# A change to a kernel

A Trainium2 kernel in Tile for eight cores. Each change is traced through the code before it is run; then its result is given, and at the end why.

## The inputs

From the reference program:

~~~python
D_MODEL = 1024
BATCH = 1
SEQ = 256
DEPTH = 2
N_MIXERS = 2
N_NSA_LAYERS = (DEPTH + 1) // 2
N_HG_LAYERS = DEPTH // 2
EPS = 1e-6
ROPE_THETA = 10000.0
NSA_HEADS = 16
NSA_KV_GROUPS = 4
NSA_HPG = NSA_HEADS // NSA_KV_GROUPS
NSA_HEAD_DIM = D_MODEL // NSA_HEADS
NSA_Q_W = NSA_HEADS * NSA_HEAD_DIM
NSA_KV_W = NSA_KV_GROUPS * NSA_HEAD_DIM
NSA_IN = 2 * NSA_Q_W + 6 * NSA_KV_W + 3 * NSA_HEADS
CMP_BLOCK = 32
CMP_STRIDE = 16
CMP_HIDDEN = 4 * NSA_HEAD_DIM
SEL_BLOCK = 64
SEL_TOPK = 16
WINDOW = 512
NSA_QBLOCK = 128
HG_EXPAND = 128
HG_HEADS = D_MODEL // HG_EXPAND
HG_KDIM = HG_EXPAND
HG_VDIM = D_MODEL // HG_HEADS
HG_K_W = HG_HEADS * HG_KDIM
HG_V_W = HG_HEADS * HG_VDIM
HG_IN = 2 * HG_K_W + 2 * HG_V_W
HG_CHUNK = 64
kernel_name = "nsa_hgrn2_interleaved_hybrid"
_drawn_inputs = setup_float32
def setup_float32(seed: int = 0) -> dict:
    key = jax.random.key(0)
    ks = jax.random.split(key, 16)
    nrm = lambda k, shape: jax.random.normal(k, shape, jnp.float32)
    w = lambda k, shape, fan_in: nrm(k, shape) * fan_in ** -0.5
    hd = NSA_HEAD_DIM
    return {
        "x": nrm(ks[0], (BATCH, SEQ, D_MODEL)),
        "norm_w": 1.0 + 0.01 * nrm(ks[1], (DEPTH, D_MODEL)),
        "nsa_w_in": w(ks[2], (N_NSA_LAYERS, D_MODEL, NSA_IN), D_MODEL),
        "nsa_pe_k": 0.02 * nrm(ks[3], (N_NSA_LAYERS, CMP_BLOCK, hd)),
        "nsa_pe_v": 0.02 * nrm(ks[4], (N_NSA_LAYERS, CMP_BLOCK, hd)),
        "nsa_wk1": w(ks[5], (N_NSA_LAYERS, CMP_BLOCK * hd, CMP_HIDDEN), CMP_BLOCK * hd),
        "nsa_wk2": w(ks[6], (N_NSA_LAYERS, CMP_HIDDEN, hd), CMP_HIDDEN),
        "nsa_wv1": w(ks[7], (N_NSA_LAYERS, CMP_BLOCK * hd, CMP_HIDDEN), CMP_BLOCK * hd),
        "nsa_wv2": w(ks[8], (N_NSA_LAYERS, CMP_HIDDEN, hd), CMP_HIDDEN),
        "nsa_w_out": w(ks[9], (N_NSA_LAYERS, NSA_Q_W, D_MODEL), NSA_Q_W),
        "hg_w_in": w(ks[10], (N_HG_LAYERS, D_MODEL, HG_IN), D_MODEL),
        "hg_lb_logits": 0.5 * nrm(ks[11], (DEPTH, HG_K_W)),
        "hg_norm": 1.0 + 0.01 * nrm(ks[12], (N_HG_LAYERS, HG_V_W)),
        "hg_w_out": w(ks[13], (N_HG_LAYERS, HG_V_W, D_MODEL), HG_V_W),
        "final_norm": 1.0 + 0.01 * nrm(ks[14], (D_MODEL,)),
    }
def setup_float32(seed=0):
    import zlib
    import numpy as np
    out = dict(_drawn_inputs(seed))
    spreads = {}
    factors = {'norm_w': 6.819,
     'nsa_pe_k': 8.0,
     'nsa_pe_v': 32.893,
     'hg_norm': 60.462,
     'final_norm': 33.144}
    for name, (base, spread) in spreads.items():
        noise = np.random.default_rng([zlib.crc32(name.encode()), seed]).standard_normal(out[name].shape)
        drawn = base * np.exp(spread * noise) if base else spread * noise
        out[name] = __import__('jax').numpy.asarray(drawn.astype(out[name].dtype))
    for name, factor in factors.items():
        out[name] = (out[name] * factor).astype(out[name].dtype)
    return out
def setup_inputs():
    return {k: jnp.asarray(v).astype(jnp.bfloat16) for k, v in setup_float32(0).items()}
~~~

## The kernel

This version passes the check below. Parts that the changes do not touch are left out, as marked.

~~~python
import numpy as np
import ml_dtypes
import concourse.bass as bass
from concourse import mybir
AF = mybir.ActivationFunctionType
ALU = mybir.AluOpType
AX = mybir.AxisListType
BF = mybir.dt.bfloat16
F32 = mybir.dt.float32
ET = mybir.EngineType
G8 = [list(range(8))]
NEG = -1.0e30
DBG = None
def input_shard_spec():
    return {}
def _consts():
    p = np.arange(128)
    c = {}
# ... lines 19 to 25 stand in the diff
    cos = np.concatenate([np.cos(ang), np.cos(ang)], 1)
    sin = np.concatenate([-np.sin(ang), np.sin(ang)], 1)
    rt = np.zeros((128, 2, 2, 64))
    for tau in range(2):
        rt[:, tau, 0] = cos[128 * tau : 128 * tau + 128]
        rt[:, tau, 1] = sin[128 * tau : 128 * tau + 128]
    n = np.arange(16)
# ... lines 33 to 43 stand in the diff
            for b in range(16):
                tok = 16 * b + 2 * j + par
                sel[j, tok % 128, tok // 128, par * 16 + b] = 1.0
    c["S"] = sel.reshape(1024, 64).astype(ml_dtypes.bfloat16)
    sumsel = (p[:, None] % 16 == n[None, :]).astype(np.float32)
    vm = np.zeros((128, 2))
    for r in range(32):
        vm[r, r // 16] = 1.0
    M = np.zeros((2, 128, 8, 128))
    D = np.zeros((2, 128, 8, 128))
    for tau in range(2):
# ... lines 55 to 66 left out
    assert np.array_equal(M[0, :, 1:], M[1, :, 1:]) and np.array_equal(D[0, :, 1:], D[1, :, 1:])
    fm = np.zeros((128, 5, 32))
# ... lines 69 to 85 left out
def _body(tc, ins, outs):
    nc = tc.nc
    C = _consts()
    dA = nc.inline_tensor(C["A"], name="cst_a")
    dF = nc.inline_tensor(C["F"], name="cst_f")
    dS = nc.inline_tensor(C["S"], name="cst_s")
    dH = nc.inline_tensor(C["H"], name="cst_h")
    dB = nc.inline_tensor(C["B"], name="cst_b")
    NF = C["F"].shape[1]
    NH = C["H"].shape[1]
# ... lines 96 to 99 left out
    sy = nc.sync
# ... lines 101 to 104 left out
    pid = nc.sync.partition_id()
    grp = pid // 2
    def dbg(name, ap):
        if DBG is not None:
            DBG.append(name)
            d = nc.dram_tensor("dbg_" + name, list(ap.shape), ap.dtype, kind="ExternalOutput")
            nc.scalar.dma_start(out=d[tuple(slice(None) for _ in ap.shape)], in_=ap)
    with tc.sbuf_pool(name="sb", bufs=1) as sb, tc.tile_pool(name="ps", bufs=1, space=bass.MemoryType.PSUM) as ps:
        def T(name, shape, dt=BF):
            return sb.tile(list(shape), dt, name=name, tag=name)
        def P(bank, name, shape, dt=F32):
# ... lines 116 to 122 stand in the diff
        act.dma_start(out=xn[:, 1, :], in_=x[0, 128:256, :])
        vec = T("vec", [16, 128])
# ... lines 125 to 145 stand in the diff
        for i, nm_ in enumerate(("nsa_pe_k", "nsa_pe_v")):
            sy.dma_start(
                out=pev[2 * i : 2 * i + 2, :],
                in_=ins[nm_][0].rearrange("c d -> (c d)").rearrange("(a r) -> a r", a=2)[:, bass.ds(pid * 128, 128)],
            )
        wkc = T("wkc", [128, 8, 512])
        sy.dma_start(out=wkc[:, 0:4, :], in_=Wk[:, 0:4, 1024:1536])
        sy.dma_start(out=wkc[:, 4:8, :], in_=Wk[:, 4:8, 1024:1536])
        w1 = T("w1", [128, 2, 2, 256])
        for kv, nm_ in enumerate(("nsa_wk1", "nsa_wv1")):
            sy.dma_start(
# ... lines 157 to 165 stand in the diff
        for kv, nm_ in enumerate(("nsa_wk2", "nsa_wv2")):
            sy.dma_start(out=w2[:, kv, :, :], in_=ins[nm_][0].rearrange("(a p) f -> p a f", p=128))
        cB = T("cB", [128, 18])
        sy.dma_start(out=cB[:], in_=dB[:, :])
        sumsel = cB[:, 0:16]
        xs = T("xs", [128, 256])
        for j in range(4):
            sy.dma_start(out=xs[32 * j : 32 * j + 32, :], in_=x[0, bass.ds(pid * 32, 32), 256 * j : 256 * j + 256])
        lbl = T("lbl", [128, 2, 128])
        gnb = T("gnb", [128, 128])
# ... lines 176 to 182 stand in the diff
            bulk.append(sy.dma_start(out=wo[:, k : k + 2, :], in_=wov[:, k : k + 2, :]))
        whg = T("whg", [128, 4, 8, 128])
        WHv = WH[0].rearrange("(k p) c -> p k c", p=128)
        def load_whg(i, off):
            return sy.dma_start(out=whg[:, i, :, :], in_=WHv[:, :, bass.ds(pid * 128 + off, 128)])
# ... lines 188 to 190 left out
        ld_ch = sy.dma_start(out=cH[:], in_=dH[:, :])
# ... lines 192 to 197 left out
        sy.dma_start(out=gnb[:], in_=ins["hg_norm"][0:1, bass.ds(pid * 128, 128)].to_broadcast([128, 128]))
        for j in range(4):
            sy.dma_start(
                out=fnb[32 * j : 32 * j + 32, :],
                in_=ins["final_norm"][256 * j : 256 * j + 256].unsqueeze(0).to_broadcast([32, 256]),
# ... lines 203 to 206 left out
        for k in range(0, 8, 2):
            wh_loads.append(sy.dma_start(out=wh[:, k : k + 2, :], in_=whv[:, k : k + 2, :]))
        epsb = T("epsb", [128, 1], F32)
        pool.memset(epsb[:], 1e-6)
        zer = T("zer", [128, 512])
        dve.memset(zer[:], 0.0)
        identf = T("identf", [128, 128], F32)
        pool.tensor_copy(identf[:], ident)
# ... lines 215 to 221 stand in the diff
        Dx = T("Dx", [128, 8, 128])
        pool.memset(Dx[:], 0.0)
        pool.tensor_copy(Dx[:, 0, :], ident)
        for l in range(1, 8):
            m = 128 >> l
            pool.tensor_copy(
                Dx[:, l, :].rearrange("p (n two m) -> p n two m", two=2, m=m)[:, :, 0, :],
                ident.rearrange("p (n two m) -> p n two m", two=2, m=m)[:, :, 0, :],
            )
        wjunk = P("H", "wjunk", [128, 512])
        def warm(n, bank=None):
            for _ in range(n):
# ... lines 234 to 246 stand in the diff
        dve.tensor_copy(vT[:], vps[:])
        ss0 = T("ss0", [128, 2], F32)
# ... lines 249 to 270 stand in the diff
                        qkp[tau][:],
                        lhsT=h[:, k, 128 * tau : 128 * tau + 128],
                        rhs=wqk[:, k, :, :].rearrange("p a c -> p (a c)"),
# ... lines 274 to 283 stand in the diff
                r0[:, tau : tau + 1],
# ... lines 285 to 296 stand in the diff
        qkT = T("qkT", [128, 3, 2, 128], F32)
        for tau in range(2):
            src = qkp[tau][:].rearrange("p (a d) -> p a d", a=4)
            dve.tensor_tensor(qc[:, tau, :, :], src, rr[:, tau, 0, :].unsqueeze(1).to_broadcast([128, 4, 64]), ALU.mult)
            for hf in range(2):
                dve.tensor_tensor(
                    qs[:, tau, :, 32 * hf : 32 * hf + 32],
                    src[:, :, 32 - 32 * hf : 64 - 32 * hf],
                    rr[:, tau, 1, 32 * hf : 32 * hf + 32].unsqueeze(1).to_broadcast([128, 4, 32]),
                    ALU.mult,
                )
# ... lines 308 to 318 stand in the diff
        gw = T("gw", [128, 2, 3, 2], F32)
        pr = T("pr", [128, 2, 2, 3, 128])
        def scores(tau):
            nk = 128 * (tau + 1)
            banks = [P("CA"[tau], f"s{tau}0", [128, 2, nk]), P("DB"[tau], f"s{tau}1", [128, 2, nk])]
            if tau == 1:
                for b in range(2):
                    for h in range(2):
                        hp = slice(64 * h, 64 * h + 64)
                        pe.matmul(
                            banks[h][:, b, 0:128], lhsT=qkT[hp, 0, 1, :], rhs=qkT[hp, 1 + b, 0, :], start=True, stop=True,
                            skip_group_check=True,
                        )
            for h in range(2):
                pe.matmul(
                    banks[h][:, :, nk - 128 : nk],
                    lhsT=ident,
                    rhs=causal.unsqueeze(1).to_broadcast([128, 2, 128]),
                    start=True,
                    stop=False,
                    skip_group_check=True,
                )
            for b in range(2):
                for h in range(2):
                    hp = slice(64 * h, 64 * h + 64)
                    pe.matmul(
                        banks[h][:, b, nk - 128 : nk], lhsT=qkT[hp, 0, tau, :], rhs=qkT[hp, 1 + b, tau, :], start=False, stop=True,
                        skip_group_check=True,
                    )
            for h in range(2):
                dve.tensor_reduce(mx[:, tau, h, :], banks[h][:], axis=AX.X, op=ALU.max)
                dve.tensor_scalar(nm[:, tau, h, :], mx[:, tau, h, :], -0.125, None, ALU.mult)
                for b in range(2):
                    dst = pr[:, b, h, 0, :] if tau == 0 else pr[:, b, h, 1:3, :].rearrange("p a k -> p (a k)")
                    act.activation(
                        dst,
                        banks[h][:, b, :],
                        AF.Exp,
                        scale=0.125,
# ... lines 358 to 411 stand in the diff
        szp = T("szp", [128, 2, 128])
        for tau in range(2):
            for k in range(8):
# ... lines 415 to 421 stand in the diff
            pool.tensor_copy(gw[:, tau, :, :], ez[:, tau, 128:134].rearrange("p (h b) -> p b h", b=3))
        ptp0 = P("C", "ptp0", [128, 4, 128], BF)
        pt0 = T("pt0", [128, 4, 128])
        pt1 = T("pt1", [128, 8, 128])
        for h in range(2):
            for b in range(2):
                pe.transpose(ptp0[:, 2 * h + b, :], pr[:, b, h, 0, :], ident)
        dve.tensor_copy(pt0[:], ptp0[:])
        for h in range(2):
            ptp1 = P("DA"[h], f"ptp1{h}", [128, 4, 128], BF)
            for b in range(2):
# ... lines 433 to 511 stand in the diff
        ogp = P("B", "ogp", [128, 256])
        for tau in range(2):
            for bs in (slice(1, 3), slice(0, 1)):
                dve.reciprocal(cf[:, tau, bs, :], ls[:, tau, bs, :])
                dve.tensor_tensor(cf[:, tau, bs, :], cf[:, tau, bs, :], gw[:, tau, bs, :], ALU.mult)
                nb = bs.stop - bs.start
                for b in range(bs.start, bs.stop):
                    (dve if b == 0 else pool).tensor_tensor(
                        szc[:, tau, b, :, :],
                        szp[:, tau, :].rearrange("p (h d) -> p h d", h=2),
                        cf[:, tau, b, :].unsqueeze(2).to_broadcast([128, 2, 64]),
                        ALU.mult,
                    )
        for tau in range(2):
            op_ = P("EF"[tau], f"op{tau}", [128, 3, 2, 64])
            for b in range(2):
                for h in range(2):
                    ap = op_[:, 1 + b, h, :]
                    if tau == 0:
                        pe.matmul(ap, lhsT=pt0[:, 2 * h + b, :], rhs=vsb[:, 0, b, :], start=True, stop=True, skip_group_check=True)
                    else:
                        for a in range(2):
                            pe.matmul(
                                ap, lhsT=pt1[:, 4 * h + 2 * b + a, :], rhs=vsb[:, a, b, :], start=a == 0, stop=a == 1,
                                skip_group_check=True,
# ... lines 537 to 542 left out
        for tau in range(2):
            for b in range(3):
                pe.matmul(
# ... lines 546 to 550 left out
                    skip_group_check=True,
# ... lines 552 to 556 left out
        with tc.collective(replica_groups=G8, shared_outs=[ogr[:]], sems=1) as cc:
            (recv,) = cc.sems
            inc = cc.remote_dma_broadcast_einops(ogr[:], ogT[:], remote_sem=recv, rearrange="R p S t -> S p R t")
            cc.wait_inc(recv, inc, acquire=[ogr[:]])
        def out_proj(bank, name, src, w, warmn):
            warm(warmn)
            y = P(bank, name, [128, 256])
            for r in range(8):
                for j in range(4):
                    pe.matmul(
                        y[32 * j : 32 * j + 32, :],
                        lhsT=src[:, r, :],
# ... lines 569 to 571 left out
                        skip_group_check=True,
                    )
            return y
        def row_rstd(name, bank, src, n):
            junk = T("junk_" + name, [128, 256], F32)
            ss = T("ss_" + name, [128, 1], F32)
            act.activation(junk[:], src, AF.Square, accum_out=ss[:])
            sp = P(bank, "sp_" + name, [128, 1])
            pe.matmul(sp[:], lhsT=pat[:], rhs=ss[:], start=True, stop=True)
            ln = T("ln_" + name, [128, 1], F32)
            act.activation(ln[:], sp[:], AF.Ln, scale=1.0 / n, bias=epsb[:])
            r = T("r_" + name, [128, 1], F32)
            act.activation(r[:], ln[:], AF.Exp, scale=-0.5)
            return r
        y1 = out_proj("A", "y1", ogr, wo, 5)
# ... lines 587 to 598 stand in the diff
            h1Ts[:],
            hTp[:].rearrange("p c (j t) -> p c j t", j=4),
# ... lines 601 to 616 stand in the diff
                (inst.ins if hasattr(inst, "ins") else inst).name,
                mybir.DependencyInfo(mybir.DependencyClass.Sync, mybir.DependencyReason.DATA),
                reason="load after the exchange",
            )
        gate(bulk[0], h1e)
# ... lines 622 to 624 left out
        dve.tensor_tensor(dl[:], lbl[:, 0, :], lbl[:, 1, :], ALU.subtract)
        dve.tensor_scalar(dl[:], dl[:], 40.0, -40.0, ALU.min, ALU.max)
        dle = T("dle", [128, 128], F32)
        act.activation(dle[:], dl[:], AF.Exp)
        act.activation(dle[:], dle[:], AF.Ln, bias=1.0)
        lb = T("lb", [128, 128], F32)
        act.activation(lb[:], dle[:], AF.Exp, scale=-1.0)
        lnb = T("lnb", [128, 128], F32)
        dve.tensor_tensor(lnb[:], dl[:], dle[:], ALU.subtract)
        halT = T("halT", [128, 8, 8, 32])
        for j in range(4):
            dst = halT[:, 2 * j : 2 * j + 2, :, :]
            src = hal[:, :, :, j, :].rearrange("p r c t -> p c r t")
            if j < 3:
                dve.tensor_copy(dst, src)
            else:
                for c2 in range(2):
                    act.copy(dst[:, c2], src[:, c2])
        def hT(k, tau):
            return halT[:, k, 4 * tau : 4 * tau + 4, :].rearrange("p r t -> p (r t)")
        warm(10)
        fp = [P("A", "fp0", [128, 128]), P("B", "fp1", [128, 128])]
# ... lines 647 to 655 stand in the diff
                for k in range(8):
                    pe.matmul(izp[:, tau, :, :], lhsT=hT(k, tau), rhs=whg[:, 2:4, k, :], start=k == 0, stop=k == 7)
        fc = T("fc", [128, 2, 128], F32)
        fe = T("fe", [128, 2, 128], F32)
        fL = T("fL", [128, 2, 128], F32)
        t2 = T("t2", [128, 2, 128], F32)
        L2 = T("L2", [128, 2, 128], F32)
        u = T("u", [128, 2, 128], F32)
# ... lines 664 to 670 stand in the diff
            act.activation(L2[:, tau, :], t2[:, tau, :], AF.Ln, bias=1.0)
# ... lines 672 to 695 stand in the diff
                if tau == 1 and half == 0:
                    pe.matmul(xp[:, 0, :], lhsT=lgf[:, 1, :], rhs=M1, start=True, stop=True, skip_group_check=True)
                    pe.matmul(xp[:, 1:4, :], lhsT=lgf[:, 1, :], rhs=Mx[:, 1:4, :], start=True, stop=False, skip_group_check=True)
                    pe.matmul(xp[:, 1:4, :], lhsT=lnk[:, 1, :], rhs=Dx[:, 1:4, :], start=False, stop=True, skip_group_check=True)
                else:
# ... lines 701 to 706 stand in the diff
        xd = P("G", "xd", [128, 2, 128])
        for tau in range(2):
# ... lines 709 to 716 stand in the diff
        warm(2)
        ac = P("C", "ac", [128, 3, 128])
        pe.matmul(ac[:, 2, :], lhsT=E[:, 0, 0, :], rhs=Q[:, 1, 0, :], start=True, stop=True, skip_group_check=True)
        pe.matmul(ac[:, 0:2, :], lhsT=zer[:, 0:128], rhs=zer[:, 0:256], start=True, stop=False, skip_group_check=True)
        acs = T("acs", [128, 3, 128])
        for tau in range(2):
            for li, m in ((1, 64), (2, 32), (3, 16)):
                for s0 in range(0, 128, 2 * m):
                    pe.matmul(
                        ac[s0 : s0 + m, tau, s0 + m : s0 + 2 * m],
                        lhsT=E[:, tau, li, s0 : s0 + m],
# ... lines 728 to 730 left out
                        skip_group_check=True,
                    )
        act.copy(acs[:], ac[:])
# ... lines 734 to 742 left out
        for tau in range(2):
# ... lines 744 to 755 left out
        for tau in range(2):
# ... lines 757 to 766 left out
        for tau in range(2):
# ... lines 768 to 773 left out
        with tc.collective(replica_groups=G8, shared_outs=[o2r[:]], sems=1) as cc:
            (recv,) = cc.sems
            inc = cc.remote_dma_broadcast_einops(o2r[:], o2T[:], remote_sem=recv, rearrange="R p S t -> S p R t")
            cc.wait_inc(recv, inc, acquire=[o2r[:]])
# ... lines 778 to 784 left out
        with tc.collective(replica_groups=G8, shared_outs=[oal[:]], sems=1) as cc:
            (recv,) = cc.sems
            inc = cc.remote_dma_broadcast_einops(oal[:], ob[:], remote_sem=recv, repeat="R p f -> S p R f")
            cc.wait_inc(recv, inc, acquire=[oal[:]])
# ... lines 789 to 791 left out
~~~

## The check

Each version is built for the chip and then run in the instruction-level simulator with its race detector on. The run must end, and the outputs must be finite and agree with the reference within bounds. A version can fail by a data race, a semaphore race, a deadlock, NaN or inf, wrong values, a read of memory that it has not written, or a refusal by the build. The simulator fills memory that was never written with NaN and refuses most reads of bytes that still belong to an earlier tile. Tile gives a tile its slot at its first write; tiles of one tag take their slots in the order in which the code first writes them, while other ready work may be reordered; a deadlock over slots is found when the kernel is built.

## Change 1, to the kernel above

~~~diff
--- before.py
+++ after.py
@@ -19,7 +19,12 @@
     ident = np.eye(128)
     causal = np.where(p[None, :] <= p[:, None], 0.0, NEG)
     pat = (p[:, None] % 32 == p[None, :] % 32) * 1.0
-    c["A"] = np.concatenate([ident, causal, pat], 1).astype(ml_dtypes.bfloat16)
+    cm = np.zeros((128, 2, 2, 16))
+    for tau in range(2):
+        tt = 128 * tau + p
+        n = np.arange(16)
+        cm[:, tau] = np.where((16 * n[None, :] + 31 <= tt[:, None]) & (n[None, :] < 15), 0.0, NEG)[:, None, :]
+    c["A"] = np.concatenate([ident, causal, pat, cm.reshape(128, 64)], 1).astype(ml_dtypes.bfloat16)
     inv = 10000.0 ** (-np.arange(32) / 32.0)
     t = np.arange(256)
     ang = t[:, None] * inv[None, :]
@@ -33,11 +38,7 @@
     angc = (16.0 * n + 31)[None, :] * inv[:, None]
     cc = np.tile(np.cos(angc), (4, 1))
     sc = np.concatenate([-np.sin(angc), np.sin(angc)] * 2, 0)
-    cm = np.zeros((128, 2, 16))
-    for tau in range(2):
-        tt = 128 * tau + p
-        cm[:, tau] = np.where((16 * n[None, :] + 31 <= tt[:, None]) & (n[None, :] < 15), 0.0, NEG)
-    c["F"] = np.concatenate([rt.reshape(128, -1), cc, sc, cm.reshape(128, -1)], 1).astype(np.float32)
+    c["F"] = np.concatenate([rt.reshape(128, -1), cc, sc, (p[:, None] // 32 == np.arange(4)[None, :]) * 1.0], 1).astype(np.float32)
     sel = np.zeros((8, 128, 2, 32))
     for j in range(8):
         for par in range(2):
@@ -116,7 +117,7 @@
             return ps.tile(list(shape), dt, name=name, tag="bank" + bank)
         xn = T("xn", [128, 2, 1024])
         act.dma_start(out=xn[:, 0, :], in_=x[0, 0:128, :])
-        cA = T("cA", [128, 384])
+        cA = T("cA", [128, 448])
         act.dma_start(out=cA[:], in_=dA[:, :])
         ident = cA[:, 0:128]
         causal = cA[:, 128:256]
@@ -125,21 +126,6 @@
         act.dma_start(out=vec[:], in_=ins["norm_w"][:, :].rearrange("l (k p) -> (l k) p", p=128))
         act.preload_act_table_set("natural_log_exp_and_others")
         Wk = W[0].rearrange("(k p) c -> p k c", p=128)
-        wqk = T("wqk", [128, 8, 4, 64])
-        wks = Wk
-        for kh in range(2):
-            ks_ = slice(4 * kh, 4 * kh + 4)
-            sy.dma_start(
-                out=wqk[:, ks_, 0:2, :].rearrange("p k a c -> p k (a c)"), in_=Wk[:, ks_, bass.ds(pid * 128, 128)]
-            )
-            for b in range(2):
-                sy.dma_start(out=wqk[:, ks_, 2 + b, :], in_=Wk[:, ks_, bass.ds(grp * 64 + 1536 + 512 * b, 64)])
-        cF = T("cF", [128, NF], F32)
-        sy.dma_start(out=cF[:], in_=dF[:, :])
-        rope = cF[:, 0:256].rearrange("p (t a d) -> p t a d", t=2, a=2)
-        cosc = cF[:, 256:272]
-        sinc = cF[:, 272:288]
-        cmask = cF[:, 288:320].rearrange("p (t n) -> p t n", t=2)
         selt = T("selt", [128, 2, 32])
         sy.dma_start(out=selt[:].rearrange("p a b -> p (a b)"), in_=dS[bass.ds(pid * 128, 128), :])
         pev = T("pev", [4, 128])
@@ -157,9 +143,24 @@
                 out=w1[:, kv, :, :],
                 in_=ins[nm_][0].rearrange("(a r) f -> r a f", a=2)[bass.ds(pid * 128, 128), :, :],
             )
+        wqk = T("wqk", [128, 8, 4, 64])
+        for kh in range(2):
+            ks_ = slice(4 * kh, 4 * kh + 4)
+            sy.dma_start(
+                out=wqk[:, ks_, 0:2, :].rearrange("p k a c -> p k (a c)"), in_=Wk[:, ks_, bass.ds(pid * 128, 128)]
+            )
+            for b in range(2):
+                sy.dma_start(out=wqk[:, ks_, 2 + b, :], in_=Wk[:, ks_, bass.ds(grp * 64 + 1536 + 512 * b, 64)])
+        cF = T("cF", [128, NF], F32)
+        sy.dma_start(out=cF[:], in_=dF[:, :])
+        rope = cF[:, 0:256].rearrange("p (t a d) -> p t a d", t=2, a=2)
+        cosc = cF[:, 256:272]
+        sinc = cF[:, 272:288]
+        rmask = cF[:, 288:292]
+        bulk = []
         wvz = T("wvz", [128, 8, 262])
         for b in range(2):
-            sy.dma_start(out=wvz[:, :, 64 * b : 64 * b + 64], in_=Wk[:, :, bass.ds(grp * 64 + 1792 + 512 * b, 64)])
+            bulk.append(sy.dma_start(out=wvz[:, :, 64 * b : 64 * b + 64], in_=Wk[:, :, bass.ds(grp * 64 + 1792 + 512 * b, 64)]))
         sy.dma_start(out=wvz[:, :, 128:256], in_=Wk[:, :, bass.ds(pid * 128 + 2608, 128)])
         sy.dma_start(out=wvz[:, :, 256:262], in_=Wk[:, :, bass.ds(pid * 6 + 2560, 6)])
         w2 = T("w2", [128, 2, 2, 64])
@@ -176,7 +177,6 @@
         fnb = T("fnb", [128, 256])
         for l in range(2):
             sy.dma_start(out=lbl[:, l, :], in_=ins["hg_lb_logits"][l : l + 1, bass.ds(pid * 128, 128)].to_broadcast([128, 128]))
-        bulk = []
         wo = T("wo", [128, 8, 1024])
         wov = ins["nsa_w_out"][0].rearrange("(k p) c -> p k c", p=128)
         for k in range(0, 8, 2):
@@ -215,7 +215,7 @@
         pat = T("pat", [128, 128], F32)
         pool.tensor_copy(pat[:], cA[:, 256:384])
         vbd = T("vbd", [32, 2, 64])
-        kbd = T("kbd", [128, 2, 16], F32)
+        kbd = T("kbd", [128, 2, 2, 16], F32)
         pool.memset(kbd[:], 0.0)
         klr = T("klr", [128, 2, 2, 4, 2, 16])
         pool.memset(klr[:], 0.0)
@@ -234,13 +234,12 @@
                 pe.matmul(wjunk[:], lhsT=zer[:, 0:128], rhs=zer[:], start=True, stop=True)
         warm(7)
         xT = [P("ABEF"[i], f"xT{i}", [128, 2, 256], BF) for i in range(4)]
-        xr = T("xr", [128, 8, 256])
         hi = T("hi", [128, 8, 256])
         lo = T("lo", [128, 8, 256])
         vps = P("G", "vps", [128, 16], BF)
         for tau in range(2):
             for k in range(8):
-                pe.transpose(xT[k // 2][:, k % 2, 128 * tau : 128 * tau + 128], xn[:, tau, 128 * k : 128 * k + 128], ident)
+                pe.transpose(xT[k % 4][:, k // 4, 128 * tau : 128 * tau + 128], xn[:, tau, 128 * k : 128 * k + 128], ident)
             if tau == 0:
                 pe.transpose(vps[:], vec[:], ident[0:16, 0:16])
         vT = T("vT", [128, 16], F32)
@@ -249,22 +248,55 @@
         sq = T("sq", [128, 2, 1024])
         act.activation(sq[:, 0, :], xn[:, 0, :], AF.Square, accum_out=ss0[:, 0:1])
         dve.scalar_tensor_tensor(sq[:, 1, :], xn[:, 1, :], 1.0, xn[:, 1, :], ALU.mult, ALU.mult, accum_out=ss0[:, 1:2])
-        for i in range(4):
-            act.copy(xr[:, 2 * i : 2 * i + 2, :], xT[i][:])
-            for k in (2 * i, 2 * i + 1):
-                if k < 4:
-                    pool.tensor_scalar(hi[:, k, :], xr[:, k, :], vT[:, k : k + 1], None, ALU.mult)
-                else:
-                    dve.tensor_scalar(hi[:, k, :], xr[:, k, :], vT[:, k : k + 1], None, ALU.mult)
-                dve.scalar_tensor_tensor(lo[:, k, :], xr[:, k, :], vT[:, k : k + 1], hi[:, k, :], ALU.mult, ALU.subtract)
         ms0 = T("ms0", [128, 2], F32)
         r0 = T("r0", [128, 2], F32)
         nr0 = T("nr0", [128, 2], F32)
         act.activation(ms0[:], ss0[:], AF.Ln, scale=1.0 / 1024, bias=epsb[:])
         act.activation(r0[:], ms0[:], AF.Exp, scale=-0.5)
         act.activation(nr0[:], r0[:], AF.Copy, scale=-1.0)
+        with tc.high_priority():
+            selr = T("selr", [128, 2, 32])
+            for tau in range(2):
+                dve.tensor_scalar(selr[:, tau, :], selt[:, tau, :], r0[:, tau : tau + 1], None, ALU.mult)
+            hsp = P("G", "hsp", [128, 8, 32])
+            for k in range(8):
+                for tau in range(2):
+                    pe.matmul(hsp[:, k, :], lhsT=xn[:, tau, 128 * k : 128 * k + 128], rhs=selr[:, tau, :], start=tau == 0, stop=tau == 1)
+            hs = T("hs", [128, 8, 32])
+            dve.tensor_tensor(hs[:], hsp[:], vT[:, 0:8].unsqueeze(2).to_broadcast([128, 8, 32]), ALU.mult)
+            pvp = P("C", "pvp", [128, 4], BF)
+            pe.transpose(pvp[:], pev[:], ident[0:4, 0:4])
+            peT = T("peT", [128, 4], F32)
+            dve.tensor_copy(peT[:], pvp[:])
+            kcp = P("G", "kcp", [128, 2, 2, 2, 16])
+            for kv in range(2):
+                for gp in range(2):
+                    for k in range(8):
+                        pe.matmul(
+                            kcp[:, kv, gp, :, :].rearrange("p a b -> p (a b)"),
+                            lhsT=wkc[:, k, 256 * kv + 128 * gp : 256 * kv + 128 * gp + 128],
+                            rhs=hs[:, k, :],
+                            start=k == 0,
+                            stop=k == 7,
+                        )
+            kcs = T("kcs", [128, 2, 2, 2, 16])
+            act.copy(kcs[:], kcp[:])
+            klr6 = klr[:].rearrange("p a v (gp g2) u b -> p a (v gp) g2 u b", g2=2)
+            for par in range(2):
+                for g2 in range(2):
+                    for a in range(2):
+                        src = kcs[64 * g2 : 64 * g2 + 64, :, :, par, a:16].rearrange("p v gp b -> p (v gp) b")
+                        src = src.unsqueeze(2).to_broadcast([64, 4, 2, 16 - a])
+                        dst = klr6[64 * par : 64 * par + 64, a, :, g2, :, 0 : 16 - a]
+                        (pool if (g2, a) == (1, 1) else dve).tensor_copy(dst, src)
+            peb = T("peb", [128, 4, 128])
+            pool.tensor_copy(peb[:], peT[:].unsqueeze(2).to_broadcast([128, 4, 128]))
+        for k in range(8):
+            src = xT[k % 4][:, k // 4, :]
+            act.activation(hi[:, k, :], src, AF.Copy, scale=vT[:, k : k + 1])
+            dve.scalar_tensor_tensor(lo[:, k, :], src, vT[:, k : k + 1], hi[:, k, :], ALU.mult, ALU.subtract)
         qkp = [P("C", "qkp0", [128, 256]), P("D", "qkp1", [128, 256])]
-        for k in range(8):
+        def qkproj(k):
             for i, h in enumerate((hi, lo)):
                 for tau in range(2):
                     pe.matmul(
@@ -274,10 +306,32 @@
                         start=(k == 0 and i == 0),
                         stop=(k == 7 and i == 1),
                     )
-        selr = T("selr", [128, 2, 32])
+        for k in range(4):
+            qkproj(k)
+        with tc.high_priority():
+            h1p = P("G", "h1p", [128, 2, 256])
+            for kv in range(2):
+                for a in range(2):
+                    pe.matmul(h1p[:, kv, :], lhsT=peb[:, 2 * kv + a, :], rhs=w1[:, kv, a, :], start=a == 0, stop=False)
+                for a in range(2):
+                    pe.matmul(
+                        h1p[:, kv, :],
+                        lhsT=klr[:, a, kv, :, :, :].rearrange("p g u b -> p (g u b)"),
+                        rhs=w1[:, kv, a, :],
+                        start=False,
+                        stop=a == 1,
+                    )
+            h1s = T("h1s", [128, 512])
+            h1r = T("h1r", [128, 512])
+            h1e = act.copy(h1s[:], h1p[:].rearrange("p a b -> p (a b)"))
+        with tc.collective(replica_groups=G8, shared_outs=[h1r[:]], sems=1) as cc:
+            (recv,) = cc.sems
+            inc = cc.remote_dma_broadcast_einops(h1r[:], h1s[:], remote_sem=recv, rearrange="R (S b) f -> S (R b) f")
+            cc.wait_inc(recv, inc, acquire=[h1r[:]])
+        for k in range(4, 8):
+            qkproj(k)
         rr = T("rr", [128, 2, 2, 64], F32)
         for tau in range(2):
-            dve.tensor_scalar(selr[:, tau, :], selt[:, tau, :], r0[:, tau : tau + 1], None, ALU.mult)
             dve.tensor_scalar(
                 rr[:, tau, :, :].rearrange("p a d -> p (a d)"),
                 rope[:, tau, :, :].rearrange("p a d -> p (a d)"),
@@ -285,12 +339,6 @@
                 None,
                 ALU.mult,
             )
-        hsp = P("G", "hsp", [128, 8, 32])
-        for k in range(8):
-            for tau in range(2):
-                pe.matmul(hsp[:, k, :], lhsT=xn[:, tau, 128 * k : 128 * k + 128], rhs=selr[:, tau, :], start=tau == 0, stop=tau == 1)
-        hs = T("hs", [128, 8, 32])
-        dve.tensor_tensor(hs[:], hsp[:], vT[:, 0:8].unsqueeze(2).to_broadcast([128, 8, 32]), ALU.mult)
         qc = T("qc", [128, 2, 4, 64], F32)
         qs = T("qs", [128, 2, 4, 64], F32)
         qkd = T("qkd", [128, 2, 3, 2, 64], F32)
@@ -308,11 +356,11 @@
             dve.tensor_tensor(qkd[:, tau, 0, :, :], qc[:, tau, 0:2, :], qs[:, tau, 0:2, :], ALU.add)
             dve.tensor_tensor(qkd[:, tau, 1:3, 0, :], qc[:, tau, 2:4, :], qs[:, tau, 2:4, :], ALU.add)
             pool.tensor_tensor(qkd[:, tau, 1:3, 1, :], qc[:, tau, 2:4, :], qs[:, tau, 2:4, :], ALU.add)
-        for tau in range(2):
+        def transp(tau):
             pT = P("AB"[tau], f"pT{tau}", [128, 3, 128])
             for i in range(3):
                 pe.transpose(pT[:, i, :], qkd[:, tau, i, :, :].rearrange("p a d -> p (a d)"), identf[:])
-            (dve.tensor_copy if tau == 0 else act.copy)(qkT[:, :, tau, :], pT[:])
+            act.copy(qkT[:, :, tau, :], pT[:])
         mx = T("mx", [128, 2, 2, 2], F32)
         nm = T("nm", [128, 2, 2, 2], F32)
         ls = T("ls", [128, 2, 3, 2], F32)
@@ -358,54 +406,10 @@
                         bias=nm[:, tau, h, b : b + 1],
                         accum_out=ls[:, tau, 1 + b, h : h + 1],
                     )
+        transp(0)
         scores(0)
-        pvp = P("E", "pvp", [128, 4], BF)
-        pe.transpose(pvp[:], pev[:], ident[0:4, 0:4])
-        peT = T("peT", [128, 4], F32)
-        dve.tensor_copy(peT[:], pvp[:])
-        kcp = P("G", "kcp", [128, 2, 2, 2, 16])
-        for kv in range(2):
-            for gp in range(2):
-                for k in range(8):
-                    pe.matmul(
-                        kcp[:, kv, gp, :, :].rearrange("p a b -> p (a b)"),
-                        lhsT=wkc[:, k, 256 * kv + 128 * gp : 256 * kv + 128 * gp + 128],
-                        rhs=hs[:, k, :],
-                        start=k == 0,
-                        stop=k == 7,
-                    )
-        kcs = T("kcs", [128, 2, 2, 2, 16])
-        act.copy(kcs[:], kcp[:])
-        klr6 = klr[:].rearrange("p a v (gp g2) u b -> p a (v gp) g2 u b", g2=2)
-        for par in range(2):
-            for g2 in range(2):
-                for a in range(2):
-                    src = kcs[64 * g2 : 64 * g2 + 64, :, :, par, a:16].rearrange("p v gp b -> p (v gp) b")
-                    src = src.unsqueeze(2).to_broadcast([64, 4, 2, 16 - a])
-                    dst = klr6[64 * par : 64 * par + 64, a, :, g2, :, 0 : 16 - a]
-                    (pool if (g2, a) == (1, 1) else dve).tensor_copy(dst, src)
-        peb = T("peb", [128, 4, 128])
-        pool.tensor_copy(peb[:], peT[:].unsqueeze(2).to_broadcast([128, 4, 128]))
+        transp(1)
         scores(1)
-        h1p = P("G", "h1p", [128, 2, 256])
-        for kv in range(2):
-            for a in range(2):
-                pe.matmul(h1p[:, kv, :], lhsT=peb[:, 2 * kv + a, :], rhs=w1[:, kv, a, :], start=a == 0, stop=False)
-            for a in range(2):
-                pe.matmul(
-                    h1p[:, kv, :],
-                    lhsT=klr[:, a, kv, :, :, :].rearrange("p g u b -> p (g u b)"),
-                    rhs=w1[:, kv, a, :],
-                    start=False,
-                    stop=a == 1,
-                )
-        h1s = T("h1s", [128, 512])
-        h1r = T("h1r", [128, 512])
-        h1e = act.copy(h1s[:], h1p[:].rearrange("p a b -> p (a b)"))
-        with tc.collective(replica_groups=G8, shared_outs=[h1r[:]], sems=1) as cc:
-            (recv,) = cc.sems
-            inc = cc.remote_dma_broadcast_einops(h1r[:], h1s[:], remote_sem=recv, rearrange="R (S b) f -> S (R b) f")
-            cc.wait_inc(recv, inc, acquire=[h1r[:]])
         vzp = [P("E", "vz0", [128, 262]), P("F", "vz1", [128, 262])]
         vsb = T("vsb", [128, 2, 2, 64])
         ez = T("ez", [128, 2, 134], F32)
@@ -415,7 +419,7 @@
                 pe.matmul(vzp[tau][:], lhsT=hi[:, k, 128 * tau : 128 * tau + 128], rhs=wvz[:, k, :], start=k == 0, stop=k == 7)
             act.activation(ez[:, tau, :], vzp[tau][:, 128:262], AF.Exp, scale=nr0[:, tau : tau + 1])
             dve.tensor_scalar(vsb[:, tau, :, :].rearrange("p b d -> p (b d)"), vzp[tau][:, 0:128], r0[:, tau : tau + 1], None, ALU.mult)
-            pool.tensor_scalar(ez[:, tau, :], ez[:, tau, :], 1.0e17, 1.0, ALU.min, ALU.add)
+            dve.tensor_scalar(ez[:, tau, :], ez[:, tau, :], 1.0e17, 1.0, ALU.min, ALU.add)
             act.activation(ez[:, tau, :], ez[:, tau, :], AF.Ln)
             act.activation(ez[:, tau, :], ez[:, tau, :], AF.Exp, scale=-1.0)
             dve.scalar_tensor_tensor(szp[:, tau, :], vzp[tau][:, 128:256], r0[:, tau : tau + 1], ez[:, tau, 0:128], ALU.mult, ALU.mult)
@@ -433,79 +437,83 @@
                 for a in range(2):
                     pe.transpose(ptp1[:, 2 * b + a, :], pr[:, b, h, 1 + a, :], ident)
             (dve.tensor_copy, act.copy)[h](pt1[:, 4 * h : 4 * h + 4, :], ptp1[:])
-        h1T = P("G", "h1T", [128, 4, 16])
-        for i in range(4):
-            pe.matmul(h1T[:, i, :], lhsT=h1r[:, 128 * i : 128 * i + 128], rhs=sumsel, start=True, stop=True)
-        thh = T("thh", [128, 4, 16], F32)
-        act.activation(thh[:], h1T[:], AF.Exp, scale=-1.0)
-        dve.tensor_scalar(thh[:], thh[:], 1.0e17, 1.0, ALU.min, ALU.add)
-        act.activation(thh[:], thh[:], AF.Ln)
-        act.activation(thh[:], thh[:], AF.Exp, scale=-1.0)
-        hsi = T("hsi", [128, 4, 16])
-        dve.tensor_tensor(hsi[:], thh[:], h1T[:], ALU.mult)
         w2d = T("w2d", [128, 2, 2, 2, 64])
         for dup in range(2):
             pool.tensor_copy(w2d[:, :, 0, dup, :], w2[:, 0, :, :])
             for hf in range(2):
                 pool.tensor_copy(w2d[:, :, 1, dup, 32 * hf : 32 * hf + 32], w2[:, 0, :, 32 - 32 * hf : 64 - 32 * hf])
-        cmp = P("G", "cmp", [128, 2, 64])
-        for sw in range(2):
+        with tc.high_priority():
+            h1T = P("G", "h1T", [128, 4, 16])
+            for i in range(4):
+                pe.matmul(h1T[:, i, :], lhsT=h1r[:, 128 * i : 128 * i + 128], rhs=sumsel, start=True, stop=True)
+            thh = T("thh", [128, 4, 16], F32)
+            act.activation(thh[:], h1T[:], AF.Exp, scale=-1.0)
+            dve.tensor_scalar(thh[:], thh[:], 1.0e17, 1.0, ALU.min, ALU.add)
+            act.activation(thh[:], thh[:], AF.Ln)
+            act.activation(thh[:], thh[:], AF.Exp, scale=-1.0)
+            hsi = T("hsi", [128, 4, 16])
+            dve.tensor_tensor(hsi[:], thh[:], h1T[:], ALU.mult)
+            cmp = P("G", "cmp", [128, 2, 64])
+            for sw in range(2):
+                for kt in range(2):
+                    pe.matmul(
+                        cmp[:, 0, 16 * sw : 16 * sw + 16],
+                        lhsT=w2d[:, kt, sw, :, :].rearrange("p u d -> p (u d)"),
+                        rhs=hsi[:, kt, :],
+                        start=kt == 0,
+                        stop=kt == 1,
+                    )
+            hsd = T("hsd", [128, 2, 2, 16])
+            for dup in range(2):
+                pool.tensor_copy(hsd[:, :, dup, :], hsi[:, 2:4, :])
             for kt in range(2):
                 pe.matmul(
-                    cmp[:, 0, 16 * sw : 16 * sw + 16],
-                    lhsT=w2d[:, kt, sw, :, :].rearrange("p u d -> p (u d)"),
-                    rhs=hsi[:, kt, :],
+                    cmp[0:32, 1, :],
+                    lhsT=hsd[:, kt, :, :].rearrange("p u b -> p (u b)"),
+                    rhs=w2[:, 1, kt, :],
                     start=kt == 0,
                     stop=kt == 1,
                 )
-        hsd = T("hsd", [128, 2, 2, 16])
-        for dup in range(2):
-            pool.tensor_copy(hsd[:, :, dup, :], hsi[:, 2:4, :])
-        for kt in range(2):
+            for i, tb in enumerate((cosc, sinc)):
+                for h in range(2):
+                    hp = slice(64 * h, 64 * h + 64)
+                    dve.tensor_tensor(kbd[hp, i, h, :], cmp[hp, 0, 16 * i : 16 * i + 16], tb[hp, :], ALU.mult)
+            dve.tensor_tensor(
+                vbd[:],
+                cmp[0:32, 1, :].unsqueeze(1).to_broadcast([32, 2, 64]),
+                cB[0:32, 16:18].unsqueeze(2).to_broadcast([32, 2, 64]),
+                ALU.mult,
+            )
+            scp = P("G", "scp", [128, 2, 2, 16])
             pe.matmul(
-                cmp[0:32, 1, :],
-                lhsT=hsd[:, kt, :, :].rearrange("p u b -> p (u b)"),
-                rhs=w2[:, 1, kt, :],
-                start=kt == 0,
-                stop=kt == 1,
-            )
-        kca = T("kca", [128, 2, 16], F32)
-        dve.tensor_tensor(kca[:, 0, :], cmp[:, 0, 0:16], cosc, ALU.mult)
-        dve.tensor_tensor(kca[:, 1, :], cmp[:, 0, 16:32], sinc, ALU.mult)
-        for h in range(2):
-            dve.tensor_tensor(
-                kbd[64 * h : 64 * h + 64, h, :], kca[64 * h : 64 * h + 64, 0, :], kca[64 * h : 64 * h + 64, 1, :], ALU.add
-            )
-        dve.tensor_tensor(
-            vbd[:],
-            cmp[0:32, 1, :].unsqueeze(1).to_broadcast([32, 2, 64]),
-            cB[0:32, 16:18].unsqueeze(2).to_broadcast([32, 2, 64]),
-            ALU.mult,
-        )
-        scp = P("G", "scp", [128, 2, 2, 16])
-        for tau in range(2):
-            pe.matmul(
-                scp[:, tau, :, :].rearrange("p h n -> p (h n)"),
-                lhsT=qkT[:, 0, tau, :],
-                rhs=kbd[:].rearrange("p h n -> p (h n)"),
-                start=True,
-                stop=True,
-            )
-        scm = T("scm", [128, 2, 2, 16], F32)
-        dve.tensor_tensor(scm[:], scp[:], cmask.unsqueeze(2).to_broadcast([128, 2, 2, 16]), ALU.add)
-        mc = T("mc", [128, 2, 2], F32)
-        dve.tensor_reduce(mc[:], scm[:], axis=AX.X, op=ALU.max)
-        dve.tensor_scalar(mc[:], mc[:], -1.0e28, None, ALU.max)
-        dve.tensor_tensor(scm[:], scm[:], mc[:].unsqueeze(3).to_broadcast([128, 2, 2, 16]), ALU.subtract)
-        pc = T("pc", [128, 2, 2, 16])
-        act.activation(pc[:], scm[:], AF.Exp, scale=0.125)
-        dve.tensor_reduce(ls[:, :, 0, :], pc[:], axis=AX.X, op=ALU.add)
-        dve.tensor_scalar(ls[:, :, 0, :], ls[:, :, 0, :], 1.0e-20, None, ALU.max)
-        pcp = P("G", "pcp", [32, 2, 128], BF)
-        for tau in range(2):
-            pe.transpose(pcp[:, tau, :], pc[:, tau, :, :].rearrange("p h n -> p (h n)"), ident)
-        pcT = T("pcT", [32, 2, 128])
-        act.copy(pcT[:], pcp[:])
+                scp[:].rearrange("p t h n -> p (t h n)"), lhsT=ident, rhs=cA[:, 384:448], start=True, stop=False, skip_group_check=True
+            )
+            for tau in range(2):
+                for i in range(2):
+                    pe.matmul(
+                        scp[:, tau, :, :].rearrange("p h n -> p (h n)"),
+                        lhsT=qkT[:, 0, tau, :],
+                        rhs=kbd[:, i, :, :].rearrange("p h n -> p (h n)"),
+                        start=False,
+                        stop=i == 1,
+                        skip_group_check=True,
+                    )
+            mc = T("mc", [128, 2, 2], F32)
+            dve.tensor_reduce(mc[:], scp[:], axis=AX.X, op=ALU.max)
+            dve.tensor_scalar(mc[:], mc[:], -1.0e28, -0.125, ALU.max, ALU.mult)
+            pc = T("pc", [128, 2, 2, 16])
+            for tau in range(2):
+                for h in range(2):
+                    act.activation(
+                        pc[:, tau, h, :], scp[:, tau, h, :], AF.Exp, scale=0.125, bias=mc[:, tau, h : h + 1],
+                        accum_out=ls[:, tau, 0, h : h + 1],
+                    )
+            dve.tensor_scalar(ls[:, :, 0, :], ls[:, :, 0, :], 1.0e-20, None, ALU.max)
+            pcp = P("G", "pcp", [32, 2, 128], BF)
+            for tau in range(2):
+                pe.transpose(pcp[:, tau, :], pc[:, tau, :, :].rearrange("p h n -> p (h n)"), ident)
+            pcT = T("pcT", [32, 2, 128])
+            act.copy(pcT[:], pcp[:])
         cf = T("cf", [128, 2, 3, 2], F32)
         szc = T("szc", [128, 2, 3, 2, 64])
         og3 = T("og3", [128, 2, 3, 2, 64])
@@ -587,12 +595,11 @@
         x1 = T("x1", [128, 256], F32)
         dve.tensor_tensor(x1[:], y1[:], xs[:], ALU.add)
         dbg("x1", x1[:])
-        r1 = row_rstd("r1", "G", x1[:], 1024)
-        h1n = T("h1n", [128, 256])
-        dve.tensor_scalar(h1n[:], x1[:], r1[:], None, ALU.mult)
+        x1b = T("x1b", [128, 256])
+        dve.tensor_copy(x1b[:], x1[:])
         hTp = P("C", "hTp", [128, 2, 128], BF)
         for c2 in range(2):
-            pe.transpose(hTp[:, c2, :], h1n[:, 128 * c2 : 128 * c2 + 128], ident)
+            pe.transpose(hTp[:, c2, :], x1b[:, 128 * c2 : 128 * c2 + 128], ident)
         h1Ts = T("h1Ts", [128, 2, 4, 32])
         g1 = vT[:, 8:16].rearrange("p (j c) -> p c j", c=2)
         hev = dve.tensor_tensor(
@@ -601,16 +608,26 @@
             g1.unsqueeze(3).to_broadcast([128, 2, 4, 32]),
             ALU.mult,
         )
+        r1 = row_rstd("r1", "G", x1[:], 1024)
         hal = T("hal", [128, 8, 2, 4, 32])
-        with tc.collective(replica_groups=G8, shared_outs=[hal[:]], sems=1) as cc:
-            (recv,) = cc.sems
+        rsl = T("rsl", [128, 8, 1], F32)
+        with tc.collective(replica_groups=G8, shared_outs=[hal[:], rsl[:]], sems=2) as cc:
+            recv, recv2 = cc.sems
             inc = cc.remote_dma_broadcast_einops(
                 hal[:].rearrange("p r c j t -> p r (c j t)"),
                 h1Ts[:].rearrange("p c j t -> p (c j t)"),
                 remote_sem=recv,
                 repeat="R p f -> S p R f",
             )
+            inc2 = cc.remote_dma_broadcast_einops(rsl[:], r1[:], remote_sem=recv2, repeat="R p f -> S p R f")
             cc.wait_inc(recv, inc, acquire=[hal[:]])
+            cc.wait_inc(recv2, inc2, acquire=[rsl[:]])
+        rs1 = T("rs1", [128, 2], F32)
+        rsm = T("rsm", [128, 2, 4], F32)
+        dve.tensor_tensor(
+            rsm[:], rsl[:].rearrange("p (a j) b -> p a (j b)", a=2), rmask.unsqueeze(1).to_broadcast([128, 2, 4]), ALU.mult
+        )
+        dve.tensor_reduce(rs1[:], rsm[:], axis=AX.X, op=ALU.add)
         def gate(dma, inst):
             tc.add_manual_dep(
                 dma.ins if hasattr(dma, "ins") else dma,
@@ -647,9 +664,10 @@
         for tau in range(2):
             for k in range(8):
                 pe.matmul(fp[tau][:], lhsT=hT(k, tau), rhs=whg[:, 0, k, :], start=k == 0, stop=k == 7)
-        qp = P("C", "qp", [128, 256])
-        for k in range(8):
-            pe.matmul(qp[:], lhsT=whg[:, 1, k, :], rhs=halT[:, k, :, :].rearrange("p r t -> p (r t)"), start=k == 0, stop=k == 7)
+        qp = P("C", "qp", [128, 2, 128])
+        for tau in range(2):
+            for k in range(8):
+                pe.matmul(qp[:, tau, :], lhsT=hT(k, tau), rhs=whg[:, 1, k, :], start=k == 0, stop=k == 7)
         izp = P("D", "izp", [128, 2, 2, 128])
         def proj_iz():
             for tau in range(2):
@@ -664,7 +682,7 @@
         lnk = T("lnk", [128, 2, 128])
         lgf = T("lgf", [128, 2, 128])
         for tau in range(2):
-            fcl = dve.tensor_scalar(fc[:, tau, :], fp[tau][:], -40.0, None, ALU.max)
+            fcl = dve.tensor_scalar(fc[:, tau, :], fp[tau][:], rs1[:, tau : tau + 1], -40.0, ALU.mult, ALU.max)
             act.activation(fe[:, tau, :], fc[:, tau, :], AF.Exp, scale=-1.0)
             act.activation(fL[:, tau, :], fe[:, tau, :], AF.Ln, bias=1.0)
             dve.tensor_tensor(t2[:, tau, :], fe[:, tau, :], lb[:], ALU.mult)
@@ -672,24 +690,33 @@
             pool.tensor_tensor(u[:, tau, :], lnb[:], fc[:, tau, :], ALU.subtract)
             dve.tensor_tensor(lgf[:, tau, :], L2[:, tau, :], fL[:, tau, :], ALU.subtract)
             dve.tensor_tensor(lnk[:, tau, :], u[:, tau, :], fL[:, tau, :], ALU.subtract)
-        def sigmoid(name, src, shape):
-            c = T(name + "_c", shape, F32)
-            dve.tensor_scalar(c[:], src, -40.0, None, ALU.max)
-            e = T(name + "_e", shape, F32)
+        def sigmoid(name, src):
+            c = T(name + "_c", [128, 2, 128], F32)
+            e = T(name + "_e", [128, 2, 128], F32)
+            sg = T(name + "_s", [128, 2, 128], F32)
+            for tau in range(2):
+                dve.tensor_scalar(c[:, tau, :], src(tau), rs1[:, tau : tau + 1], -40.0, ALU.mult, ALU.max)
             act.activation(e[:], c[:], AF.Exp, scale=-1.0)
-            sg = T(name + "_s", shape, F32)
             act.activation(e[:], e[:], AF.Ln, bias=1.0)
             act.activation(sg[:], e[:], AF.Exp, scale=-1.0)
             return c, sg
         gate(wh_loads[0], fcl)
-        qcl, qsg = sigmoid("q", qp[:], [128, 256])
+        qcl, qsg = sigmoid("q", lambda tau: qp[:, tau, :])
+        qn = T("qn", [128, 2, 128])
+        dve.tensor_tensor(qn[:], qcl[:], qsg[:], ALU.mult)
         qsil = T("qsil", [128, 2, 128])
-        dve.tensor_tensor(qsil[:].rearrange("p a b -> p (a b)"), qcl[:], qsg[:], ALU.mult)
         proj_iz()
+        def q_transposes():
+            qtp = P("C", "qtp", [128, 2, 128], BF)
+            for tau in range(2):
+                pe.transpose(qtp[:, tau, :], qn[:, tau, :], ident)
+            act.copy(qsil[:], qtp[:])
         E = T("E", [128, 2, 8, 128])
         Q = T("Q", [128, 2, 8, 128])
         Ed = T("Ed", [128, 2, 128])
         for half in range(2):
+            if half == 1:
+                q_transposes()
             for tau in range(2):
                 xp = P("EFAB"[2 * half + tau], f"xp{half}{tau}", [128, 4, 128])
                 lv = slice(4 * half, 4 * half + 4)
@@ -701,6 +728,9 @@
                     pe.matmul(xp[:], lhsT=lgf[:, tau, :], rhs=Mx[:, lv, :], start=True, stop=False, skip_group_check=True)
                     pe.matmul(xp[:], lhsT=lnk[:, tau, :], rhs=Dx[:, lv, :], start=False, stop=True, skip_group_check=True)
                 act.activation(E[:, tau, lv, :], xp[:], AF.Exp)
+        for half in range(2):
+            for tau in range(2):
+                lv = slice(4 * half, 4 * half + 4)
                 dve.tensor_tensor(
                     Q[:, tau, lv, :], E[:, tau, lv, :], qsil[:, tau, :].unsqueeze(1).to_broadcast([128, 4, 128]), ALU.mult
                 )
@@ -709,8 +739,9 @@
             pe.matmul(xd[:, tau, :], lhsT=lnk[:, tau, :], rhs=ident, start=True, stop=True)
         act.activation(Ed[:], xd[:], AF.Exp)
         vh = T("vh", [128, 2, 128])
-        act.copy(vh[:], izp[:, :, 0, :])
-        zc, zsg = sigmoid("z", izp[:, :, 1, :], [128, 2, 128])
+        for tau in range(2):
+            dve.tensor_scalar(vh[:, tau, :], izp[:, tau, 0, :], rs1[:, tau : tau + 1], None, ALU.mult)
+        zc, zsg = sigmoid("z", lambda tau: izp[:, tau, 1, :])
         pool.tensor_tensor(zc[:], zc[:], gnb[:].unsqueeze(1).to_broadcast([128, 2, 128]), ALU.mult)
         szg = T("szg", [128, 2, 128])
         pool.tensor_tensor(szg[:], zc[:], zsg[:], ALU.mult)
~~~

### Trace

1. The diff, in order.
- `c["A"]` gains 64 mask columns; `cA` becomes [128, 448].
- `c["F"]` swaps the 32 mask columns for 4 `rmask` columns.
- `wqk` and `cF` loads move after `w1`. `bulk` now starts with the two `wvz` loads.
- `kbd` becomes [128,2,2,16]; `xr` goes; the `xT` index becomes `[k % 4][:, k // 4]`.
- The hsp, pvp, kcp, klr, peb, h1p chain and the h1 exchange move ahead, under `high_priority`. `pvp` moves from bank E to C.
- `hi`/`lo` read PSUM directly; `qkproj` is split around the exchange.
- `transp` and `scores` alternate; one `ez` operation moves from pool to dve.
- The compressed scores receive their mask through the PE.
- `x1b` replaces `h1n`; `rsl` travels beside `hal` with a second semaphore; `rs1` scales fp, qp and izp.
- `qp` becomes token-major, followed by `qtp` transposes in bank C; the Q products move to a later loop.

2. Constants. `rt.reshape` gives 2·2·64 = 256 columns, cc 16, sc 16, mask 4: 292 in all, and `NF` follows the shape. `rmask = cF[:, 288:292]` is in range. For A, 3·128 + 2·2·16 = 448, and `cA[:, 384:448]` is in (tau, head, n) order, matching `"p t h n -> p (t h n)"`. `pat` still takes 256:384.

3. Does any gated load feed its own gate? `gate(bulk[0], h1e)` now holds the first `wvz` load until `h1e = act.copy(h1s[:], ...)`. `h1e` needs `h1p`, hence `peb` (from `pev`), `klr` (from `wkc`, `selt`, `xn`, `vec`) and `w1`. The sync loads among these are written before `wvz`, and `xn`, `vec` and `cA` come on the act queue. `qkproj(0..3)`, ahead of h1p in the code, needs `wqk`, also before `wvz`. Loads behind it (`w2`, `cB`, `xs`) are consumed after the exchange. No cycle appears. Lines 622 to 624 are left out, so other uses of `bulk` indices cannot be checked.

4. Can priority turn the bank G order round? `vps` must precede `hsp`, because `hs` reads both `hsp` and `vT`, and `vT` comes from `vps`. If `hsp` took the slot first it could never be released. Tiles of one tag are first written in code order, so `vps`, `hsp`, `kcp`, `h1p`, `h1T`, `cmp`, `scp`, `pcp` follow in turn, each drained by reads needing no later G tile. That closes it.

5. The other banks. C: `pvp` (drained into `peT`), `qkp0`, `s00`, `ptp0`. D: `qkp1`, `s01`. A: `xT0`, `pT0`, `s10`; B: `xT1`, `pT1`, `s11`. E and F: `xT2`, `xT3`, then `vz0`, `vz1`. `qkp0` needs all of hi/lo, which release the `xT` tiles. `scores(0)` waits for the rope products that read `qkp`, and those need only `rr`. No later tile is needed to release an earlier one.

6. `xT` indexing. Trip k=0 writes `xT[0][:,0]`, k=3 `xT[3][:,0]`, k=7 `xT[3][:,1]`; the reader uses the same `k % 4`, `k // 4`. The act reads bf16 PSUM and writes SBUF. `lo` takes one PSUM tensor, one SBUF tensor and a pointer scalar, within the Trainium skill's PSUM page limit of one PSUM tensor input on VectorE. ACT and DVE share a bank here, but same-bank pairs of two engines are serialized within a tensor.

7. qk accumulation. `start=(k == 0 and i == 0)` and `stop=(k == 7 and i == 1)` are unchanged; the gap holds only h1p matmuls in G. Does `h1p` starting kv=1 spoil kv=0? The skill says `first_mm` clears bits over the bank and leaves data. kv=0 has finished its four matmuls, so its sums stay.

8. The `scp` group. The identity matmul with `start=True` covers all 64 columns, setting their bits; the four fp32 matmuls, 32 columns each, add for i=0 and 1. `kbd[hp, i, h, :]` is filled only on the diagonal head; the memset supplies zero elsewhere. Summing over i gives cos plus sin parts, as `kca` did. A fully masked row: max −1e30 is clamped to −1e28, times −0.125 gives 1.25e27; the exponent is −1.25e29 + 1.25e27, so exp is 0 and `ls` becomes 1e-20. A live row gives exp(0.125·(s − max)). Nothing non-finite arises.

9. Who fills `ls[:, tau, 0, h]`? Each of four activations writes its own column by `accum_out` before the dve clamp. All four are covered.

10. The exchange of `hal` and `rsl`. `r1` is [128,1]; `pat` sums partitions equal mod 32, so partition p holds the factor of token p % 32. `rsl[p, R]` is that of token 32R + p % 32. For token 128·tau + p, R = 4·tau + p // 32; `rmask` picks j = p // 32, and reducing four products gives `rs1[p, tau]`. At p=0, tau=0: R=0. At p=127, tau=1: R=7, token 255. Correct.

11. Could one increment meet both waits? `recv` goes with `inc` and `recv2` with `inc2`, each acquiring its own buffer: `hal` and `rsl`. The two sends count on separate semaphores, so neither wait can be met by the other's increments. `r1` and `h1Ts` have single writers before the sends.

12. Scaling. Previously `h1n` = x1·r1 passed through linear projections; now projections of x1·g1 are multiplied per token. `fp`, `qp` and `izp` all have tokens on partitions, so `rs1[:, tau : tau + 1]` is the right axis. Clamps at −40 follow the multiply. `vh` and z are scaled too.

13. `qsil`. It was channel by token; `qp` is now token by channel, `qn` likewise, and `pe.transpose(qtp[:, tau, :], qn[:, tau, :], ident)` restores it. `qtp` (bf16 out, bf16 in, even runs) follows `qp` in C and precedes `ac`. The half-1 call writes `qsil` before the later Q loop reads it; all eight Q levels are written before `ac`. No early read.

14. Space. `xr` frees 4 KiB per partition; `qn`, `x1b`, `rsl`, `kbd` growth and the rest are smaller.

15. No fault is found. The riskiest access is the `wvz` load now gated on `h1e`; the order of sync loads closes it on the printed lines. Next is `hsp` in bank G, closed by code-order first writes. The forecast is that the check passes, with residual doubt in the unseen gate lines.

Verdict before the run: it passes the check (chance of passing: 79 in 100).

### Result

The version passed the check.

## Why change 1 passed

A near version produced NaN or inf:

~~~text
concourse.bass_interp.WorkerFailure: Worker process crashed during simulation: 3 (exit code 1)
Worker 3 raised bass_rust.NonfiniteError: r_r1_661 has 8 nan elements, 3.125%
~~~

From that version to this one:

~~~diff
--- before.py
+++ after.py
@@ -611,5 +611,5 @@
         r1 = row_rstd("r1", "G", x1[:], 1024)
         hal = T("hal", [128, 8, 2, 4, 32])
-        rsl = T("rsl", [128, 8, 2])
+        rsl = T("rsl", [128, 8, 1], F32)
         with tc.collective(replica_groups=G8, shared_outs=[hal[:], rsl[:]], sems=2) as cc:
             recv, recv2 = cc.sems
@@ -620,5 +620,5 @@
                 repeat="R p f -> S p R f",
             )
-            inc2 = cc.remote_dma_broadcast_einops(rsl[:], r1[:].bitcast(BF), remote_sem=recv2, repeat="R p f -> S p R f")
+            inc2 = cc.remote_dma_broadcast_einops(rsl[:], r1[:], remote_sem=recv2, repeat="R p f -> S p R f")
             cc.wait_inc(recv, inc, acquire=[hal[:]])
             cc.wait_inc(recv2, inc2, acquire=[rsl[:]])
@@ -626,5 +626,5 @@
         rsm = T("rsm", [128, 2, 4], F32)
         dve.tensor_tensor(
-            rsm[:], rsl[:].bitcast(F32).rearrange("p (a j) b -> p a (j b)", a=2), rmask.unsqueeze(1).to_broadcast([128, 2, 4]), ALU.mult
+            rsm[:], rsl[:].rearrange("p (a j) b -> p a (j b)", a=2), rmask.unsqueeze(1).to_broadcast([128, 2, 4]), ALU.mult
         )
         dve.tensor_reduce(rs1[:], rsm[:], axis=AX.X, op=ALU.add)
~~~

The place most easily broken is the second send of the exchange, which carries `r1`. The passing line is `inc2 = cc.remote_dma_broadcast_einops(rsl[:], r1[:], remote_sem=recv2, ...)` with `rsl = T("rsl", [128, 8, 1], F32)`: source and destination are float32 tiles under one view, one element per rank.

The near version sent `r1[:].bitcast(BF)` into a bf16 `rsl` of [128, 8, 2] and bitcast it back for the product. The bytes are the same, but each float32 was read as two bf16 numbers. The low half of a float32 is arbitrary mantissa bits; where bits 14 to 7 are all ones, that half is a bf16 NaN or inf although the float is finite. The message, "r_r1_661 has 8 nan elements, 3.125%", names the source tile `r1`: 3.125% makes 256 elements, which is 128 × 2 halves, so the tile was judged through the bf16 view. Eight fits two tokens' factors, each held by four partitions because `pat` sums equal p mod 32 (likely). The deciding rule, that the simulator tests an operand's values in the view's dtype, comes from the message.

`cc.wait_inc(recv2, inc2, acquire=[rsl[:]])` executes nothing itself, but makes the later read of `rsl` in the `rsm` product wait for the count.

On a chip. No chip run of this version is shown, and a pass in the simulator leaves that open.

The trace in hindsight. Step 10 decided the layout and step 11 the two semaphores; both hold. Step 10 did not look at the dtype in which `r1` travels, the point on which the near version failed.

Step 14 holds: `xr` freed 8·256·2 = 4096 bytes per partition; `rsm`, `rs1`, `qn`, `x1b` and similar are each smaller, the new `kbd` half adds 128 bytes and the q tiles keep their size; the step only leaves the total unsummed. Step 1 is false in one detail: the `with tc.collective(...)` block of the h1 exchange stands after the second `tc.high_priority()` block, not under it. No later step turns on this.

Step 3 rested on left-out gate lines; the pass settles that doubt for the build and the simulator, as it does the bank G order of step 4.

To carry over. When a change sends a float32 tile to other cores, check that source, destination and reader keep its float32 view: seen as bf16, the low halves of finite values can be NaN, which this simulator refuses.
